# A change to a kernel

A Trainium2 kernel in raw Bass. Each change is traced through the code before it is run; then its result is given, and at the end why.

## The inputs

From the reference program:

~~~python
D_MODEL = 1024
BATCH = 1
SEQ = 128
DEPTH = 2
DEC_BATCH = 1
DEC_SEQ = 128
PAST_LEN = 128
GRID_W = 64
N_EVEN = (DEPTH + 1) // 2
N_ODD = DEPTH // 2
N_MOD = 6
NORM_EPS = 1e-6
HY_W = D_MODEL // 2
HY_ORDER = 2
HY_SHORT = 3
HY_EMB = 33
HY_BANDS = (HY_EMB - 1) // 2
HY_FFN = 64
HY_TARGET = 1e-2
HY_FAST = 0.3
HY_SLOW = 1.5
RW_W = D_MODEL // 2
RW_N = 64
RW_H = RW_W // RW_N
RW_WLORA = 32
RW_ALORA = 32
RW_GLORA = 96
RW_LN_EPS = 64e-5
RW_PROJ = 3 * RW_W + 2 * RW_WLORA + 2 * RW_ALORA + RW_GLORA
P_EVEN = 3 * HY_W + RW_PROJ
GD_H = 8
GD_DK = 128
GD_DV = 128
GD_QK = GD_H * GD_DK
GD_W = GD_H * GD_DV
GD_CONV = 3
GD_CHUNK = 64
P_ODD = 2 * GD_QK + 2 * GD_W + 4 * GD_H
D_FF = 2816
N_EXP = 8
TOP_K = 2
E_FF = 3584
kernel_name = 'hybrid_hyena_rwkv7_gdn_diffusion_step'
~~~

The reference program's inputs, by name, type and shape:

~~~text
x_prompt: float32 [1, 128, 1024]
x_sample: float32 [1, 128, 1024]
state_rwkv: float32 [1, 1, 2, 8, 64, 64]
state_gdn: float32 [1, 1, 2, 8, 128, 128]
c: float32 [1, 1024]
c_ctx: float32 [1024]
ada_w: float32 [2, 1024, 6144]
ada_b: float32 [2, 6144]
norm_mix_g: float32 [2, 1024]
norm_ffn_g: float32 [2, 1024]
final_norm_g: float32 [1024]
e_w_in: float32 [1, 1024, 3296]
e_hy_conv_w: float32 [1, 3, 1536]
e_hy_conv_b: float32 [1, 1536]
e_hf_w1: float32 [1, 33, 64]
e_hf_b1: float32 [1, 64]
e_hf_freq1: float32 [1, 64]
e_hf_w2: float32 [1, 64, 64]
e_hf_b2: float32 [1, 64]
e_hf_freq2: float32 [1, 64]
e_hf_w3: float32 [1, 64, 2048]
e_hy_bias: float32 [1, 2, 512]
e_rw_mu: float32 [1, 1760]
e_rw_w0: float32 [1, 2, 512]
e_rw_w2: float32 [1, 2, 32, 512]
e_rw_a0: float32 [1, 2, 512]
e_rw_a2: float32 [1, 2, 32, 512]
e_rw_g2: float32 [1, 96, 512]
e_rw_kk: float32 [1, 512]
e_rw_ka: float32 [1, 512]
e_rw_rk: float32 [1, 8, 64]
e_rw_ln_w: float32 [1, 512]
e_rw_ln_b: float32 [1, 512]
e_w_out: float32 [1, 1024, 1024]
e_ffn_w_in: float32 [1, 1024, 5632]
e_ffn_w_out: float32 [1, 2816, 1024]
o_w_in: float32 [1, 1024, 4128]
o_conv_w: float32 [1, 3, 3072]
o_A_log: float32 [1, 2, 8]
o_dt_bias: float32 [1, 2, 8]
o_norm_g: float32 [1, 128]
o_w_out: float32 [1, 1024, 1024]
o_router: float32 [1, 1024, 8]
o_moe_w_in: float32 [1, 8, 1024, 7168]
o_moe_w_out: float32 [1, 8, 3584, 1024]
~~~

## The kernel

This version passes the check below. Parts that the changes do not touch are left out, as marked.

~~~python
import math
from contextlib import ExitStack
import numpy as np
import concourse.bass as bass
from concourse import mybir
F32 = mybir.dt.float32
U8 = mybir.dt.uint8
I32 = mybir.dt.int32
ALU = mybir.AluOpType
ACT = mybir.ActivationFunctionType
AX = mybir.AxisListType
P = 128
T = 128
NS = 2
TT = NS * T
# ... lines 16 to 18 left out
RWC = 4
RWN = 64
KAPPA = math.exp(-0.5)
GH = 8
FF = 2816
NE = 8
# ... lines 25 to 31 stand in the diff
ODD_IN_TILES = 9
EXP_TILES = 21
# ... lines 34 to 46 left out
for _name, _k in PARAM_SIZES:
    PCOL[_name] = (_n, _k)
# ... lines 49 to 55 stand in the diff
CCOL = {}
NCONST = []
# ... lines 58 to 63 left out
def constants():
    i = np.arange(P)
    row, col = i[:, None], i[None, :]
# ... lines 67 to 86 left out
    f["reset"] = r
    f["iota"] = np.broadcast_to(col, (P, P))
# ... lines 89 to 94 stand in the diff
    low = np.zeros((LEVELS, P, P), np.float32)
# ... lines 96 to 104 stand in the diff
    an = (np.float32(2.0 * math.pi) * k / T)[:, None].astype(np.float32) * bands[None, :]
    feats = np.concatenate([t[:, None], np.cos(an), -np.sin(an)], -1).astype(np.float32).T.copy()
    deltas = np.abs(np.linspace(math.log(1e-2) / 0.3, math.log(1e-2) / 1.5, 512, dtype=np.float32))
    win = np.exp(-t[:, None] * deltas[None, :]).astype(np.float32)
# ... lines 109 to 113 left out
    tok = np.arange(T)
    rr, cc = (tok // 64).astype(np.float32), (tok % 64).astype(np.float32)
# ... lines 116 to 119 left out
def program(nc, A, O):
    ctx = ExitStack()
    with ctx:
        def sb(name, shape, dt=F32, where=ctx):
            return where.enter_context(nc.sbuf_tensor(name, shape, dt))
        sems = {}
        def sem(name):
            if name not in sems:
                sems[name] = ctx.enter_context(nc.semaphore(name))
            return sems[name]
        class Link:
            def __init__(self, name):
                self.sem, self.n = sem(name), 0
            def __call__(self, eng, ins):
                self.n += 1
                ins.then_inc(self.sem, 1)
                eng.wait_ge(self.sem, self.n)
            def last(self, eng, ins):
                self.n += 1
                ins.then_inc(self.sem, 1)
            def sync(self, eng):
                eng.wait_ge(self.sem, self.n)
        ps = [ctx.enter_context(nc.psum_tensor(f"bank{i}", [P, 512], F32)) for i in range(8)]
        ring = sb("ring", [P, RING, TILE])
# ... lines 144 to 156 stand in the diff
            n = 1
            for k in shape:
                n *= k
            assert floats[0] + n <= ARENA, (floats[0], n, ARENA)
            ap = arena[0:rows, floats[0]:floats[0] + n]
            floats[0] += n
            if len(shape) == 1:
                return ap
            names = "abcd"[:len(shape)]
            return ap.rearrange(f"p ({' '.join(names)}) -> p {' '.join(names)}", **{names[i]: shape[i] for i in range(len(shape))})
# ... lines 167 to 173 left out
        def cc(name):
# ... lines 175 to 182 stand in the diff
        dve_link, act_link, pool_link = Link("dve_link"), Link("act_link"), Link("pool_link")
# ... lines 184 to 189 left out
        def arrived(eng, n):
            eng.wait_ge(s_slot[n % RING], 16 * (n // RING + 1))
# ... lines 192 to 201 left out
        class Norm:
            def __init__(self, sub, sq):
                self.k, self.sub, self.sq = norm_no[0], sub, sq
                norm_no[0] += 1
# ... lines 206 to 216 left out
            def act_root(self, act, bank):
                act.wait_ge(s_ss, self.k + 1)
                nc.scalar.activation(rstd[:], bank[:, 0:TT], ACT.Sqrt, scale=1.0 / D, bias=cc("eps6")).then_inc(s_rt, 1)
# ... lines 220 to 413 left out
        m_u = floats[0]
        pad = take(4, NS, T + 2)
# ... lines 416 to 422 stand in the diff
        s_rwc = sem("rwkv_params_loaded")
        EC = 26
        def projected(eng, m, last, first, before=0):
            if m % 4 == 3 or m == last:
                used(eng, first + m // 4)
            else:
                eng.wait_ge(s_p, before + m - m // 4 + 1)
        with nc.Block() as block:
            @block.sync
            def _(sp):
                sp.dma_start(mask_f, A["masks"]).then_inc(s_par, 16)
                for dst, src in ((lora, A["lora"]), (s0, A["s0rw"])):
                    sp.dma_start(dst, src).then_inc(s_rwc, 16)
# ... lines 436 to 442 left out
            def _(act):
                act.wait_ge(s_pz, 1)
                for m in range(EC):
# ... lines 446 to 448 left out
                    rows = 96 if m == EC - 1 else P
                    src = ps[m % 4][0:rows, 0:TT].rearrange("p (s t) -> p s t", s=NS)
                    nc.scalar.activation(pad[0:rows, m % 4, :, 1:T + 1], src, ACT.Copy).then_inc(s_pad, 1)
# ... lines 452 to 499 left out
        with nc.Block() as block:
# ... lines 501 to 514 left out
            def _(pe):
# ... lines 516 to 520 left out
                for o in range(2):
                    for s in range(NS):
# ... lines 523 to 532 left out
                        nc.tensor.matmul(ps[5][:], cc("dft_s"), vt[:, 0, s, :], start=True, stop=True).then_inc(s_z, 1)
# ... lines 534 to 570 left out
        s_id, s_T, s_U = ([sem(f"{n}{g}") for g in range(2)] for n in ("identity_set", "T_level_done", "U_level_done"))
# ... lines 572 to 635 stand in the diff
        vtok = take(NS, T)
        Q, W = take(TT), take(TT)
# ... lines 638 to 647 stand in the diff
        eh = [take(NS) for _ in range(2)]
        sst = s0
# ... lines 650 to 662 stand in the diff
                                          sem("ln_root_done"))
        s_gg, s_stored = sem("gate_lora_done"), sem("state_stored")
        v3 = lambda ap: ap.rearrange("p (s t) -> p s t", s=NS)
# ... lines 666 to 668 left out
        with nc.Block() as block:
            @block.sync
            def _(sp):
                feed(sp, FIRST["ada1"] + 12)
                sp.wait_ge(s_Y, RWC)
# ... lines 674 to 678 left out
            def _(pool):
                for part in (*bk, s0s[0], AT[0], Ab[0], s0s[1], AT[1], Ab[1]):
                    nc.gpsimd.memset(part, 0.0).then_inc(s_zero, 1)
# ... lines 682 to 688 stand in the diff
                nc.scalar.activation(rwp[0:64, 12, :], rwp[0:64, 12, :], ACT.Tanh).then_inc(s_tanh, 1)
# ... lines 690 to 693 left out
                def key_norm(c):
                    act.wait_ge(s_kss, c + 1)
                    nc.scalar.activation(knm, ps[7][:, 256:512], ACT.Sqrt).then_inc(s_krt, 1)
# ... lines 697 to 699 left out
                def deviation(c):
                    act.wait_ge(s_vr, c + 1)
                    nc.scalar.activation(std, ps[6][:, TT:2 * TT], ACT.Sqrt, scale=1 / 64.0, bias=cc("lneps")).then_inc(s_std, 1)
                key_squares(0)
                key_norm(0)
                for c in range(RWC):
# ... lines 706 to 708 left out
                    nc.scalar.activation(vtok.rearrange("p s t -> p (s t)"), ps[7][:, 256:512], ACT.Copy).then_inc(s_tks, 1)
# ... lines 710 to 719 left out
                    for g in range(2):
                        act.wait_ge(s_Q, 2 * c + g + 1)
                        incl, excl, sign = (Qs[0], Ws[0], -KAPPA) if g == 0 else (Ws[1], Qs[1], KAPPA)
                        nc.scalar.activation(ar[g][:, 0, :], excl, ACT.Exp, scale=sign).then_inc(s_exp, 1)
                        nc.scalar.activation(ar[g][:, 1, :], incl, ACT.Exp, scale=sign).then_inc(s_exp, 1)
                        nc.scalar.activation(sgs[g], incl, ACT.Exp, scale=-sign).then_inc(s_exp, 1)
                        nc.scalar.activation(eh[g], hp[g], ACT.Exp, scale=-KAPPA).then_inc(s_exp, 1)
                    for g in range(2):
# ... lines 728 to 730 left out
                        nc.scalar.activation(bkt[g].rearrange("p a t -> p (a t)"), ps[6][:, TT:2 * TT], ACT.Copy).then_inc(s_tks, 1)
                    if c < RWC - 1:
                        key_squares(c + 1)
                    for l in range(1, LEVELS):
                        inv.act_level(act, c, l)
                        if l == 1 and c < RWC - 1:
                            key_norm(c + 1)
                        if l == 3 and c:
# ... lines 739 to 747 stand in the diff
            def _(pe):
# ... lines 749 to 762 left out
                for c in range(RWC):
                    if c:
                        pe.wait_ge(s_U[1], c * NU[1])
                        pe.wait_ge(s_Ys, c)
                        pe.wait_ge(s_bons, c)
                    pe.wait_ge(s_krt, c + 1)
# ... lines 769 to 778 left out
                    for g in range(2):
# ... lines 780 to 782 left out
                        for G in ada_groups(c, g):
                            pe_ada(pe, G)
                        pe.wait_ge(s_unit, k + 1)
                        pe.wait_ge(s_sg, 4 * (c + 1))
# ... lines 787 to 793 stand in the diff
                            tok = slice(s * T, (s + 1) * T)
# ... lines 795 to 802 stand in the diff
                        pe.wait_ge(s_tks, 3 * c + 1 + g)
                        for i in range(2):
                            for hh in range(2):
                                mm = nc.tensor.matmul(ps[6][:, TT + i * T:TT + (i + 1) * T], bk[hh][:, i, 0:T], ident,
                                                      start=(hh == 0), stop=(hh == 1))
# ... lines 808 to 814 stand in the diff
                            unit_key(c + 1)
                        if l == 2 and c:
# ... lines 817 to 842 stand in the diff
                        s, hh = divmod(q, 2)
                        rows, tok = slice(64 * hh, 64 * hh + 64), slice(s * T, (s + 1) * T)
                        out = ps[6][rows, tok]
                        for g in range(2):
                            nc.tensor.matmul(out, Zs[g][:, q, :], AT[g][:, q, 1, :], start=(g == 0), stop=False)
# ... lines 848 to 868 left out
            def _(dve):
# ... lines 870 to 872 left out
                def unit_key(c):
                    dve.wait_ge(s_krt, c + 1)
# ... lines 875 to 890 left out
                for c in range(RWC):
# ... lines 892 to 912 left out
                    def unit(g):
# ... lines 914 to 924 left out
                        for i, f in enumerate((avs[g], kd)):
                            for hh in range(2):
                                rows = slice(64 * hh, 64 * hh + 64)
                                ins = V.tensor_tensor(bk[hh][rows, i, :], sgs[g][rows], f[rows], ALU.mult)
                                if (i, hh) != (1, 1):
                                    dve_link.last(dve, ins)
                        ins.then_inc(s_unit, 1)
                        if c:
                            dve.wait_ge(s_Y, c)
                        for hh in range(2):
                            rows = slice(64 * hh, 64 * hh + 64)
                            V.tensor_scalar(s0s[g][rows, hh, :], s0[rows, g, c, :], eh[g][rows, 1:2], None, ALU.mult)\
                                .then_inc(s_s0, 1)
                    def select(g):
                        k = 2 * c + g
                        for G in ada_groups(c, g):
                            dve_ada(dve, G)
# ... lines 942 to 944 left out
                        for q in range(4):
                            V.copy_predicated(AT[g][:, q].rearrange("p (i a) t -> p i a t", i=2),
# ... lines 947 to 957 stand in the diff
                    sums(1)
# ... lines 959 to 968 left out
                    for l in range(1, LEVELS):
                        inv.dve_level(dve, c, l)
                        if l == 1 and c < RWC - 1:
                            unit_key(c + 1)
                        if l == 2 and c:
# ... lines 974 to 982 stand in the diff
                        dve.wait_ge(s_S, 2 * c + g + 1)
                        for hh in range(2):
                            rows = slice(64 * hh, 64 * hh + 64)
                            ins = V.tensor_scalar(sst[rows, g, c, :], ps[2 + g][rows, 64 * hh:64 * hh + 64],
                                                  eh[g][rows, 0:1], None, ALU.mult)
                        ins.then_inc(s_Ss, 1)
# ... lines 989 to 1125 left out
        with nc.Block() as block:
# ... lines 1127 to 1217 left out
            def _(dve):
# ... lines 1219 to 1255 left out
                dve_link(dve, V.tensor_copy(Gp, ps[5][:, 0:32].rearrange("p (d s h) -> p s d h", d=2, s=2)))
# ... lines 1257 to 1263 stand in the diff
        Dg = [take(4, T) for _ in range(2)]
        Rh = [take(4, T) for _ in range(2)]
# ... lines 1266 to 1275 left out
        s_df, s_gam, s_er, s_gm, s_qd = (sem("decay_args_ready"), sem("decays5_done"), sem("row_exps_done"),
# ... lines 1277 to 1284 stand in the diff
        NORM_LEVEL = 2
        router = arena[:, ARENA - DC * NE:].rearrange("p (j e) -> p j e", j=DC)
        assert floats[0] <= ARENA - DC * NE
        PAIRS = GH // 2
        BT_BANK, AT_BANK = (6, 5), (7, 3)
        with nc.Block() as block:
            @block.sync
            def _(sp):
                for i in range(PAIRS):
                    if i:
                        sp.wait_ge(s_O5, i)
# ... lines 1296 to 1299 left out
                    sp.wait_ge(s_sts, i + 1)
# ... lines 1301 to 1303 left out
            def _(pool):
# ... lines 1305 to 1312 stand in the diff
                        pool.wait_ge(s_gam, k + 1)
                        nc.gpsimd.affine_select(out=Dg[g], in_=Dg[g], pattern=[[0, 4], [1 if g == 0 else -1, T]],
# ... lines 1315 to 1319 left out
            def _(act):
                def root(i):
# ... lines 1322 to 1324 left out
                    nc.scalar.activation(rsg, ps[6][:], ACT.Sqrt, scale=1.0 / P, bias=cc("eps6")).then_inc(s_rt6, 1)
# ... lines 1326 to 1332 stand in the diff
                        act.wait_ge(s_df, k + 1)
                        nc.scalar.activation(Dg[g], Dg[g], ACT.Exp).then_inc(s_gam, 1)
                        act.wait_ge(s_row, k + 1)
                        if i:
                            act.wait_ge(s_O5, i)
                        nc.scalar.activation(qd[g].rearrange("p h t -> p (h t)"), ps[2 + g][:, TT:2 * TT], ACT.Exp)\
                            .then_inc(s_er, 1)
                    for g in range(2):
                        act.wait_ge(s_At, 2 * i + g + 1)
                        nc.scalar.activation(Dg[g].rearrange("p q t -> p (q t)"), ps[AT_BANK[g]][:], ACT.Copy).then_inc(s_ats, 1)
                    for l in range(1, LEVELS):
# ... lines 1344 to 1352 stand in the diff
                    act.wait_ge(s_Os, i + 1)
# ... lines 1354 to 1356 left out
            def _(pe):
                tri = [cc("tri_f"), cc("tri_b")]
                def sum_squares(i):
                    pe.wait_ge(s_sq6, i + 1)
# ... lines 1361 to 1367 stand in the diff
                    for hh in range(2):
                        h = 2 * i + hh
                        for s in range(NS):
                            tok = slice(s * T, (s + 1) * T)
                            mm = nc.tensor.matmul(ps[hh][:, s * TT:(s + 1) * TT].rearrange("p (a t) -> p a t", a=2),
                                                  qkv[:, GH + h, tok], qkv[:, h:h + GH + 1:GH, tok], start=True, stop=True)
                    mm.then_inc(s_kq, 1)
                    for g in range(2):
                        for q in range(4):
                            s, hh = divmod(q, 2)
                            col = gg[:, s, 8 * g + 2 * i + hh:8 * g + 2 * i + hh + 1].broadcast_to([P, P])
# ... lines 1379 to 1393 left out
                    if i:
                        pe.wait_ge(s_Os, i)
                        pe.wait_ge(s_sts, i)
                    pe.wait_ge(s_ke, i + 1)
# ... lines 1398 to 1403 left out
                    pe.wait_ge(s_R, 2 * i + 2)
                    for g in range(2):
                        pe.wait_ge(s_A, 2 * i + g + 1)
                        for q in range(4):
# ... lines 1408 to 1424 stand in the diff
                    for hh in range(2):
                        for s in range(NS):
                            q = 2 * s + hh
                            out = ps[6][:, hh * TT + s * T:hh * TT + (s + 1) * T]
# ... lines 1429 to 1440 stand in the diff
            def _(dve):
# ... lines 1442 to 1449 left out
                for i in range(PAIRS):
                    h0 = 2 * i
                    for g in range(2):
                        k = 2 * i + g
                        dve.wait_ge(s_row, k + 1)
                        for q in range(4):
                            s, hh = divmod(q, 2)
                            ins = V.tensor_scalar(Dg[g][:, q], ps[2 + g][:, q * T:(q + 1) * T],
                                                  Gp[:, s, 8 * g + h0 + hh:8 * g + h0 + hh + 1], 0.0, ALU.subtract, ALU.min)
                        ins.then_inc(s_df, 1)
                    dve.wait_ge(s_vk, 2 * i + 2)
                    for g in range(2):
                        for hh in range(2):
                            c = 8 * g + h0 + hh
                            ins = V.tensor_scalar(kend[g][:, hh], ps[5][:, hh * T:(hh + 1) * T], eE[:, c:c + 1], None, ALU.mult)
                    ins.then_inc(s_ke, 1)
                    dve.wait_ge(s_vt5, i + 1)
                    dve.wait_ge(s_ks, i + 1)
                    for g in range(2):
# ... lines 1469 to 1472 left out
                        for q in range(4):
                            s, hh = divmod(q, 2)
                            c = 8 * g + h0 + hh
                            ins = V.tensor_scalar(Rh[g][:, q], Rh[1][:, q] if s == 0 else Rh[g][:, q], beta[:, s, c:c + 1],
                                                  None, ALU.mult)
                        ins.then_inc(s_R, 1)
# ... lines 1479 to 1481 left out
                    for g in range(2):
# ... lines 1483 to 1489 left out
                        for hh in range(2):
                            kq = ps[hh][:].rearrange("p (s a t) -> p s a t", s=2, a=2)
                            d = Dg[g][:, hh:4:2]
                            ins = V.tensor_tensor(d, kq[:, :, 1], d, ALU.mult)
                        ins.then_inc(s_bt, 1)
                    for g in range(2):
                        dve.wait_ge(s_btt, 2 * i + g + 1)
                        for q in range(4):
                            s, hh = divmod(q, 2)
                            c = 8 * g + h0 + hh
                            ins = V.scalar_tensor_tensor(Am[g][:, q], ps[BT_BANK[g]][:, q * T:(q + 1) * T], nbe[:, s, c:c + 1],
                                                         selm[:, 4 + g, :], ALU.mult, ALU.mult)
                        ins.then_inc(s_A, 1)
# ... lines 1503 to 1514 stand in the diff
                dve_link.sync(dve)
        WIDE, MID, HALF = T, 3 * T // 4, T // 2
# ... lines 1517 to 1533 left out
        L, cnt, wd, sel = take(NS, NE), take(NS, NE), take(NS, NE), take(NS, NE)
# ... lines 1535 to 1539 left out
        tok, tokr, toks = take(NE), take(NE), take(NE)
# ... lines 1541 to 1662 left out
        floats[0] = m_experts
# ... lines 1664 to 1674 left out
            def __init__(self, caps, pos, at, base, slot, used, signals):
                self.caps, self.pos, self.at, self.base, self.slot, self.used = caps, pos, at, base, slot, used
                (self.P, self.Pw, self.gat, self.hA, self.sil, self.act, self.tr, self.aT, self.Ct, self.C, self.ye, self.sc,
                 self.acc) = signals
# ... lines 1679 to 2002 left out
    table, masks, feats, window, posT = constants()
# ... lines 2004 to 2082 left out
~~~

## The check

Each version is built for the chip and then run in the instruction-level simulator with its race detector on. The run must end, and the outputs must be finite and agree with the reference within bounds. A version can fail by a data race, a semaphore race, a deadlock, NaN or inf, wrong values, a read of memory that it has not written, or a refusal by the build. The simulator fills memory that was never written with NaN and refuses most reads of bytes that still belong to an earlier tile.

## Change 1, to the kernel above

~~~diff
--- before.py
+++ after.py
@@ -25,7 +25,9 @@
 EFF = 3584
 RING = 7
 TILE = 4096
-LEVELS = 7
+LEVELS = 6
+HB64 = P // 2
+NMASK = 2 * LEVELS * HB64 + 6 * P + 2 * HB64
 EVEN_IN_TILES = 7
 FFN_IN_TILES = 11
 FFN_OUT_TILES = 6
@@ -49,7 +51,7 @@
     _n += _k
 NPARAM = _n
 CONST_SIZES = [[("ident", 128), ("ones", 128), ("bones", 128), ("reset", 256), ("iota", 128),
-                ("eps6", 1), ("lneps", 1), ("one", 1), ("tie", 64)],
+                ("eps6", 1), ("lneps", 1), ("one", 1), ("tie", 64), ("eye64", 64)],
                [("dft_c", 128), ("dft_s", 128), ("inv_c", 128), ("inv_s", 128)],
                [("tri_f", 128), ("tri_b", 128), ("tri_sf", 128), ("tri_sb", 128), ("incl_f", 128), ("incl_b", 128),
                 ("strict_f", 128), ("strict_b", 128)]]
@@ -89,6 +91,7 @@
     f["eps6"] = np.full((P, 1), 1e-6)
     f["lneps"] = np.full((P, 1), 64e-5)
     f["one"] = np.ones((P, 1))
+    f["eye64"] = (row % 64 == col[:, 0:64])
     e = np.arange(8)
     f["tie"] = np.broadcast_to((e[None, :] < e[:, None]).reshape(1, 64), (P, 64))
     table = [np.concatenate([np.asarray(f[n], np.float32).reshape(P, k) for n, k in g], 1) for g in CONST_SIZES]
@@ -96,9 +99,11 @@
     for l in range(LEVELS):
         b = 1 << l
         low[l] = ((row // b) % 2 == 1) & (col // b == row // b - 1)
-    lev = np.concatenate([low.transpose(1, 0, 2), low.transpose(2, 0, 1)], 1).reshape(P, -1)
+    def compact(m):
+        return np.concatenate([m[..., 0:64, 0:64], m[..., 64:P, 64:P]], -2)
+    lev = np.concatenate([compact(low).transpose(1, 0, 2), compact(low.transpose(0, 2, 1)).transpose(1, 0, 2)], 1).reshape(P, -1)
     sel = np.concatenate([row < col, row <= col, row > col, row >= col, col < row, col > row], 1).astype(np.float32)
-    masks = np.concatenate([lev, sel], 1)
+    masks = np.concatenate([lev, sel, compact((col < row) + 0.0), compact((col > row) + 0.0)], 1).astype(np.float32)
     k = np.arange(T, dtype=np.float32)
     t = (k / np.float32(T - 1)).astype(np.float32)
     bands = np.linspace(1e-4, 15, 16, dtype=np.float32)
@@ -144,13 +149,13 @@
         xT = sb("xT", [P, DC, TT])
         par = sb("par", [P, NPARAM])
         con0 = sb("con0", [P, NCONST[0]])
-        masks = sb("masks", [P, 2 * LEVELS * P + 6 * P], U8)
+        masks = sb("masks", [P, NMASK], U8)
         mod = sb("mod", [P, 2, 48, 2])
         scl = sb("scl", [P, 4, DC, 2])
         rstd = sb("rstd", [P, TT])
         silc = sb("silc", [P, DC, 32])
         ARENA = (nc.SBUF_PARTITION_SIZE_BYTES - 16384 - 768 - 4 * (RING * TILE + DC * TT + NPARAM + NCONST[0] + 192 + 64 + TT + 256)
-                 - 2 * LEVELS * P - 6 * P) // 4 // 8 * 8
+                 - NMASK) // 4 // 8 * 8
         arena = sb("arena", [P, ARENA])
         floats = [0]
         def take(*shape, rows=P):
@@ -175,8 +180,10 @@
             g, o, k = CCOL[name]
             return cons[g][:, o:o + k]
         ident, ones, bones = cc("ident"), cc("ones"), cc("bones")
-        lvl = masks[:, 0:2 * LEVELS * P].rearrange("p (u l t) -> p u l t", u=2, l=LEVELS)
-        selm = masks[:, 2 * LEVELS * P:].rearrange("p (k t) -> p k t", k=6)
+        n_lvl = 2 * LEVELS * HB64
+        lvl = masks[:, 0:n_lvl].rearrange("p (u l t) -> p u l t", u=2, l=LEVELS)
+        selm = masks[:, n_lvl:n_lvl + 6 * P].rearrange("p (k t) -> p k t", k=6)
+        selc = masks[:, n_lvl + 6 * P:].rearrange("p (k t) -> p k t", k=2)
         s_const = sem("const_loaded")
         s_slot = [sem(f"slot{i}_loaded") for i in range(RING)]
         s_used = sem("tiles_used")
@@ -416,7 +423,7 @@
         tmp = take(2, NS, T)
         mus = take(2, 14)
         s_p, s_pad, s_pz, s_pc = sem("proj_done"), sem("proj_padded"), sem("pads_zeroed"), sem("pad_consumed")
-        mask_f = take(2 * LEVELS * P + 6 * P)
+        mask_f = take(NMASK)
         lora = arena[:, ARENA - 1024:ARENA - 512]
         s0 = arena[:, ARENA - 512:].rearrange("p (g c v) -> p g c v", g=2, c=4)
         assert floats[0] <= ARENA - 1024
@@ -572,64 +579,113 @@
         s_X, s_Xs, s_TX, s_XU = ([sem(f"{n}{g}") for g in range(2)] for n in ("AT_done", "AT_copied", "TAT_done", "TATt_done"))
         NT, NU = (LEVELS - 1, LEVELS), (LEVELS, LEVELS - 1)
         NTX, NXU = (LEVELS - 2, LEVELS - 1), (LEVELS - 1, LEVELS - 2)
+        blk = lambda h: slice(HB64 * h, HB64 * h + HB64)
+        s_Z, s_Zs = ([sem(f"{n}{g}") for g in range(2)] for n in ("solved", "solution_copied"))
         class Inversion:
-            def __init__(self):
-                self.T = [take(4, T) for _ in range(2)]
-                self.U = [take(4, T) for _ in range(2)]
-                self.X = [take(4, T) for _ in range(2)]
+            def __init__(self, n):
+                self.n = n
+                self.T = [take(4, HB64) for _ in range(2)]
+                self.U = [take(4, HB64) for _ in range(2)]
+                self.X = [take(4, HB64) for _ in range(2)]
+                self.H = [take(4, n)] * 2
+                self.Z = [take(4, n) for _ in range(2)]
                 self.final = [self.U[0], self.T[1]]
             def pool_reset(self, pool, g):
-                eye = ident.unsqueeze(1).broadcast_to([P, 4, T])
+                eye = cc("eye64").unsqueeze(1).broadcast_to([P, 4, HB64])
                 nc.gpsimd.tensor_copy(self.T[g], eye).then_inc(s_id[g], 1)
                 nc.gpsimd.tensor_copy(self.U[g], eye).then_inc(s_id[g], 1)
-            def level_mask(self, upper, l):
-                return lvl[:, upper, l, :].unsqueeze(1).broadcast_to([P, 4, T])
+            def level_mask(self, upper, l, rows=slice(0, P)):
+                return lvl[rows, upper, l, :].unsqueeze(1).broadcast_to([rows.stop - rows.start, 4, HB64])
             def dve_first(self, dve, r, g, low, up):
                 dve.wait_ge(s_id[g], 2 * (r + 1))
-                nc.vector.copy_predicated(self.T[g], self.level_mask(0, 0), low).then_inc(s_T[g], 1)
-                nc.vector.copy_predicated(self.U[g], self.level_mask(1, 0), up).then_inc(s_U[g], 1)
+                for dst, src, upper, done in ((self.T[g], low, 0, s_T[g]), (self.U[g], up, 1, s_U[g])):
+                    for rows, part in src:
+                        ins = nc.vector.copy_predicated(dst[rows], self.level_mask(upper, 0, rows), part)
+                    ins.then_inc(done, 1)
             def pe_level(self, pe, r, l, up):
                 for g in range(2):
                     pe.wait_ge(s_T[g], r * NT[g] + l)
                     for q in range(4):
-                        mm = nc.tensor.matmul(ps[g][:, q * T:(q + 1) * T], up[g][:, q], self.T[g][:, q], start=True, stop=True)
+                        for h in range(2):
+                            mm = nc.tensor.matmul(ps[g][blk(h), q * HB64:(q + 1) * HB64], up(g, q, h), self.T[g][blk(h), q],
+                                                  start=True, stop=True, tile_position=(HB64 * h, HB64 * h))
                     mm.then_inc(s_X[g], 1)
                 for g in range(2):
                     pe.wait_ge(s_U[g], r * NU[g] + l)
                     pe.wait_ge(s_Xs[g], r * (LEVELS - 1) + l)
                     if l < LEVELS - 1 or g == 1:
                         for q in range(4):
-                            mm = nc.tensor.matmul(ps[2 + g][:, q * T:(q + 1) * T], self.U[g][:, q], self.X[g][:, q],
-                                                  start=True, stop=True)
+                            for h in range(2):
+                                mm = nc.tensor.matmul(ps[2 + g][blk(h), q * HB64:(q + 1) * HB64], self.U[g][blk(h), q],
+                                                      self.X[g][blk(h), q], start=True, stop=True, tile_position=(HB64 * h, HB64 * h))
                         mm.then_inc(s_TX[g], 1)
                     if l < LEVELS - 1 or g == 0:
                         for q in range(4):
-                            mm = nc.tensor.matmul(ps[4 + g][:, q * T:(q + 1) * T], self.X[g][:, q], self.U[g][:, q],
-                                                  start=True, stop=True)
+                            for h in range(2):
+                                mm = nc.tensor.matmul(ps[4 + g][blk(h), q * HB64:(q + 1) * HB64], self.X[g][blk(h), q],
+                                                      self.U[g][blk(h), q], start=True, stop=True, tile_position=(HB64 * h, HB64 * h))
                         mm.then_inc(s_XU[g], 1)
             def act_level(self, act, r, l):
                 for g in range(2):
                     act.wait_ge(s_X[g], r * (LEVELS - 1) + l)
-                    nc.scalar.activation(self.X[g].rearrange("p q t -> p (q t)"), ps[g][:], ACT.Copy).then_inc(s_Xs[g], 1)
+                    nc.scalar.activation(self.X[g].rearrange("p q t -> p (q t)"), ps[g][:, 0:4 * HB64], ACT.Copy).then_inc(s_Xs[g], 1)
             def dve_level(self, dve, r, l):
                 for g in range(2):
                     if l < LEVELS - 1 or g == 1:
                         dve.wait_ge(s_TX[g], r * NTX[g] + l)
                         dve.wait_ge(s_T[g], r * NT[g] + l)
                         nc.vector.copy_predicated(self.T[g], self.level_mask(0, l),
-                                                  ps[2 + g][:].rearrange("p (q t) -> p q t", q=4)).then_inc(s_T[g], 1)
+                                                  ps[2 + g][:, 0:4 * HB64].rearrange("p (q t) -> p q t", q=4)).then_inc(s_T[g], 1)
                     if l < LEVELS - 1 or g == 0:
                         dve.wait_ge(s_XU[g], r * NXU[g] + l)
                         dve.wait_ge(s_U[g], r * NU[g] + l)
                         nc.vector.copy_predicated(self.U[g], self.level_mask(1, l),
-                                                  ps[4 + g][:].rearrange("p (q t) -> p q t", q=4)).then_inc(s_U[g], 1)
-            def pe_final(self, pe, r, g):
-                pe.wait_ge(s_U[0] if g == 0 else s_T[1], (r + 1) * LEVELS)
+                                                  ps[4 + g][:, 0:4 * HB64].rearrange("p (q t) -> p q t", q=4)).then_inc(s_U[g], 1)
+            def pe_solve(self, pe, r, rhs, rhs_ready, lower):
+                n = self.n
+                for g in range(2):
+                    pe.wait_ge(s_U[0] if g == 0 else s_T[1], (r + 1) * LEVELS)
+                    rhs_ready(g)
+                    for q in range(4):
+                        for h in range(2):
+                            mm = nc.tensor.matmul(ps[g][blk(h), q * n:(q + 1) * n], self.final[g][blk(h), q], rhs[g][blk(h), q],
+                                                  start=(q == 0), stop=False, tile_position=(HB64 * h, HB64 * h), skip_group_check=True)
+                    mm.then_inc(s_Z[g], 1)
+                for g in range(2):
+                    a, b = g, 1 - g
+                    pe.wait_ge(s_Zs[g], 3 * r + 1)
+                    for q in range(4):
+                        mm = nc.tensor.matmul(ps[2 + g][blk(b), q * n:(q + 1) * n], lower[g][blk(a), q, blk(b)], self.Z[g][blk(a), q],
+                                              start=True, stop=True, tile_position=(HB64 * a, HB64 * b))
+                    mm.then_inc(s_Z[g], 1)
+                for g in range(2):
+                    b = 1 - g
+                    pe.wait_ge(s_Zs[g], 3 * r + 2)
+                    for q in range(4):
+                        mm = nc.tensor.matmul(ps[g][blk(b), q * n:(q + 1) * n], self.final[g][blk(b), q], self.H[g][blk(b), q],
+                                              start=False, stop=True, tile_position=(HB64 * b, HB64 * b), skip_group_check=True)
+                    mm.then_inc(s_Z[g], 1)
+            def solution_part(self, eng, r, g, k):
+                rows = blk(g if k == 0 else 1 - g)
+                dst = (self.H if k == 1 else self.Z)[g][rows].rearrange("p q v -> p (q v)")
+                eng.wait_ge(s_Z[g], 3 * r + k + 1)
+                return dst, ps[2 + g if k == 1 else g][rows, 0:4 * self.n]
+            def act_solve(self, act, r):
+                for k in range(3):
+                    dst, src = self.solution_part(act, r, 0, k)
+                    nc.scalar.activation(dst, src, ACT.Copy).then_inc(s_Zs[0], 1)
+            def dve_solve(self, dve, r):
+                for k in range(3):
+                    dst, src = self.solution_part(dve, r, 1, k)
+                    nc.vector.tensor_copy(dst, src).then_inc(s_Zs[1], 1)
+            def solved(self, eng, r):
+                for g in range(2):
+                    eng.wait_ge(s_Zs[g], 3 * r)
         drop(m_rw)
         m_keep = floats[0]
-        inv = Inversion()
+        inv = Inversion(RWN)
         AT = [take(4, 4, T) for _ in range(2)]
-        Ab = [take(4, T) for _ in range(2)]
+        Ab = [take(4, HB64) for _ in range(2)]
         ar = [take(2, TT) for _ in range(2)]
         bk = [take(2, TT) for _ in range(2)]
         bkt = [take(2, T) for _ in range(2)]
@@ -638,10 +694,10 @@
         sg, av, kd = take(TT), take(TT), take(TT)
         kk, ksq, knm = take(TT), Q, W
         bon = take(TT)
-        Gs = [inv.X[g][:, 0:2, :].rearrange("p a (b v) -> p (a b) v", b=2) for g in range(2)]
-        Zs = [inv.X[g][:, 2:4, :].rearrange("p a (b v) -> p (a b) v", b=2) for g in range(2)]
-        half = lambda x, i: x[:, 2 * i:2 * i + 2, :].rearrange("p a t -> p (a t)")
-        sgs, avs, Qs, Ws = ([sg, half(inv.X[0], 0)], [av, half(inv.X[0], 1)], [Q, half(inv.X[1], 0)], [W, half(inv.X[1], 1)])
+        Gs, Zs = [take(4, RWN) for _ in range(2)], inv.Z
+        sgs, avs = ([x, G.rearrange("p q v -> p (q v)")] for x, G in ((sg, Gs[0]), (av, Gs[1])))
+        Qs, Ws = [Q, take(TT)], [W, take(TT)]
+        assert floats[0] + TT + 4 * NS <= ARENA - 1024
         LORA_BANK = [[(6, 0), (4, TT)], [(5, TT), (0, 0)]]
         s0s = [take(2, RWN) for _ in range(2)]
         hp = [take(NS) for _ in range(2)]
@@ -650,13 +706,14 @@
         y4 = yT[:, 4:8, :].rearrange("p c t -> p (c t)")
         g2 = AT[1].rearrange("p q k t -> p (q k t)")[0:96, 0:512]
         ybuf, std = Q, W
+        RHS_LEVEL = 3
         s_zero = sem("scores_zeroed")
         s_kr, s_ksq, s_kss, s_krt = sem("kk_raw_ready"), sem("kk_squared"), sem("kk_sumsq_done"), sem("kk_root_done")
         s_tanh, s_sigg = sem("lora_tanh_done"), sem("lora_gate_done")
         s_lor, s_sg, s_Q, s_exp, s_unit = (sem("lora_done"), sem("sigmoids_done"), sem("decay_sums_ready"),
                                            sem("decays_ready"), sem("unit_ready"))
         s_gen, s_sel, s_tk, s_tks = sem("scores_done"), sem("scores_masked"), sem("tok_major_done"), sem("tok_major_copied")
-        s_G, s_Gs, s_Z, s_Zs = sem("rhs_done"), sem("rhs_copied"), sem("solved"), sem("solution_copied")
+        s_G, s_Gs = sem("rhs_done"), sem("rhs_copied")
         s_Y, s_Ys, s_S, s_Ss = sem("rw_out_done"), sem("rw_out_copied"), sem("rw_state_done"), sem("rw_state_copied")
         s_s0, s_bon, s_bss, s_bons = sem("s0_scaled"), sem("bonus_arg_ready"), sem("bonus_sum_done"), sem("bonus_ready")
         s_mn, s_yc, s_ysq, s_vr, s_std = (sem("ln_mean_done"), sem("ln_centred"), sem("ln_squared"), sem("ln_var_done"),
@@ -682,7 +739,7 @@
                 for c in range(RWC):
                     for g in range(2):
                         if c:
-                            pool.wait_ge(s_Z, 2 * c)
+                            pool.wait_ge(s_Z[g], 3 * c)
                         inv.pool_reset(pool, g)
             @block.scalar
             def _(act):
@@ -739,9 +796,12 @@
                             square(c - 1)
                         if l == 4 and c:
                             deviation(c - 1)
-                    for g in range(2):
-                        act.wait_ge(s_G, 2 * c + g + 1)
-                        nc.scalar.activation(Gs[g].rearrange("p q v -> p (q v)"), ps[g][:, 0:TT], ACT.Copy).then_inc(s_Gs, 1)
+                        if l == RHS_LEVEL:
+                            act.wait_ge(s_G, 2 * c + 2)
+                            for g in range(2):
+                                nc.scalar.activation(Gs[g].rearrange("p q v -> p (q v)"), ps[7][:, g * TT:(g + 1) * TT], ACT.Copy)\
+                                    .then_inc(s_Gs, 1)
+                    inv.act_solve(act, c)
                 square(RWC - 1)
                 deviation(RWC - 1)
             @block.tensor
@@ -787,7 +847,7 @@
                         if k:
                             pe.wait_ge(s_sel, 6 * k)
                         if c and g == 0:
-                            pe.wait_ge(s_Zs, 2 * c)
+                            inv.solved(pe, c)
                             pe.wait_ge(s_Ss, 2 * c)
                         for q in range(4):
                             s, hh = divmod(q, 2)
@@ -795,8 +855,10 @@
                             for i in range(2):
                                 nc.tensor.matmul(ps[q][:, i * TT:(i + 1) * TT].rearrange("p (a t) -> p a t", a=2),
                                                  bk[hh][:, i, tok], ar[g][:, :, tok], start=True, stop=True)
-                            mm = nc.tensor.matmul(ps[4 + hh][:, s * T:(s + 1) * T], ar[g][:, 0, tok], bk[hh][:, 0, tok],
-                                                  start=True, stop=True)
+                            for h in range(2):
+                                part = slice(s * T + HB64 * h, s * T + HB64 * h + HB64)
+                                mm = nc.tensor.matmul(ps[4 + hh][blk(h), s * HB64:(s + 1) * HB64], ar[g][:, 0, part], bk[hh][:, 0, part],
+                                                      start=True, stop=True, tile_position=(0, HB64 * h))
                         mm.then_inc(s_gen, 1)
                         for G in ada_groups(c, g):
                             pe_ada_t(pe, G, adac3)
@@ -808,7 +870,7 @@
                         mm.then_inc(s_tk, 1)
                     pe.wait_ge(s_tks, 3 * c + 3)
                     pe.wait_ge(s_sel, 6 * (2 * c + 2))
-                    up = [AT[0][:, :, 0, :], Ab[1]]
+                    up = lambda g, q, h: AT[0][blk(h), q, 0, blk(h)] if g == 0 else Ab[1][blk(h), q]
                     for l in range(1, LEVELS):
                         inv.pe_level(pe, c, l, up)
                         if l == 1 and c < RWC - 1:
@@ -817,26 +879,23 @@
                             mean(c - 1)
                         if l == 3 and c:
                             variance(c - 1)
-                    for g in range(2):
-                        if g == 0:
-                            pe.wait_ge(s_s0, 4 * c + 4)
-                        for s in range(NS):
-                            if s:
-                                nc.tensor.matmul(ps[g][:, T:2 * T].rearrange("p (h v) -> p h v", h=2), ar[g][:, 0, T:TT],
-                                                 s0s[g], start=True, stop=False)
-                            for hh in range(2):
-                                q = 2 * s + hh
-                                mm = nc.tensor.matmul(ps[g][:, q * RWN:(q + 1) * RWN], AT[g][:, q, 2, :],
-                                                      vtok[:, s, 64 * hh:64 * hh + 64], start=(s == 0), stop=(s == 0 or hh == 1))
-                        mm.then_inc(s_G, 1)
-                    for g in range(2):
-                        inv.pe_final(pe, c, g)
-                        pe.wait_ge(s_Gs, 2 * c + g + 1)
-                        for q in range(4):
-                            mm = nc.tensor.matmul(ps[g][:, TT + q * RWN:TT + (q + 1) * RWN], inv.final[g][:, q], Gs[g][:, q, :],
-                                                  start=True, stop=True)
-                        mm.then_inc(s_Z, 1)
-                    pe.wait_ge(s_Zs, 2 * c + 2)
+                        if l == RHS_LEVEL:
+                            for g in range(2):
+                                if g == 0:
+                                    pe.wait_ge(s_s0, 4 * c + 4)
+                                    if c < RWC - 1:
+                                        pe.wait_ge(s_krt, c + 2)
+                                for s in range(NS):
+                                    if s:
+                                        nc.tensor.matmul(ps[7][:, g * TT + T:(g + 1) * TT].rearrange("p (h v) -> p h v", h=2), ar[g][:, 0, T:TT],
+                                                         s0s[g], start=True, stop=False)
+                                    for hh in range(2):
+                                        q = 2 * s + hh
+                                        mm = nc.tensor.matmul(ps[7][:, g * TT + q * RWN:g * TT + (q + 1) * RWN], AT[g][:, q, 2, :],
+                                                              vtok[:, s, 64 * hh:64 * hh + 64], start=(s == 0), stop=(s == 0 or hh == 1))
+                                mm.then_inc(s_G, 1)
+                    inv.pe_solve(pe, c, Gs, lambda g: pe.wait_ge(s_Gs, 2 * c + g + 1), [AT[g][:, :, 0, :] for g in range(2)])
+                    inv.solved(pe, c + 1)
                     if c:
                         pe.wait_ge(s_std, c)
                     for q in range(4):
@@ -947,11 +1006,13 @@
                                               selm[:, 2 * g:2 * g + 2, :].unsqueeze(1).broadcast_to([P, 2, 2, T]),
                                               ps[q][:].rearrange("p (i a t) -> p i a t", i=2, a=2)).then_inc(s_sel, 1)
                         for hh in range(2):
-                            V.copy_predicated(Ab[g][:, hh:4:2, :], selm[:, 4 + g, :].unsqueeze(1).broadcast_to([P, 2, T]),
-                                              v3(ps[4 + hh][:, 0:TT])).then_inc(s_sel, 1)
+                            V.copy_predicated(Ab[g][:, hh:4:2, :], selc[:, g, :].unsqueeze(1).broadcast_to([P, 2, HB64]),
+                                              v3(ps[4 + hh][:, 0:T])).then_inc(s_sel, 1)
                     def first(g):
                         dve.wait_ge(s_sel, 6 * (2 * c + g + 1))
-                        low, up = (Ab[0], AT[0][:, :, 0, :]) if g == 0 else (AT[1][:, :, 0, :], Ab[1])
+                        diag = [(blk(h), AT[g][blk(h), :, 0, blk(h)]) for h in range(2)]
+                        whole = [(slice(0, P), Ab[g])]
+                        low, up = (whole, diag) if g == 0 else (diag, whole)
                         inv.dve_first(dve, c, g, low, up)
                     sums(0)
                     unit(0)
@@ -974,9 +1035,7 @@
                             centre(c - 1)
                         if l == 4 and c:
                             norm(c - 1)
-                    for g in range(2):
-                        dve.wait_ge(s_Z, 2 * c + g + 1)
-                        V.tensor_copy(Zs[g].rearrange("p q v -> p (q v)"), ps[g][:, TT:2 * TT]).then_inc(s_Zs, 1)
+                    inv.dve_solve(dve, c)
                     dve.wait_ge(s_Y, c + 1)
                     V.tensor_copy(yT[:, 4 + c, :], ps[6][:, 0:TT]).then_inc(s_Ys, 1)
                     for g in range(2):
@@ -1257,7 +1316,7 @@
                 dve_link(dve, V.tensor_scalar(eG, eG, -1.0, None, ALU.mult))
         drop(m_gd)
         m_inv = floats[0]
-        inv = Inversion()
+        inv = Inversion(T)
         m_qk = floats[0]
         QK = [take(4, T) for _ in range(2)]
         Am = [take(4, T) for _ in range(2)]
@@ -1277,8 +1336,8 @@
                                          sem("decays_masked"), sem("q_decayed"))
         s_bt, s_btt, s_A, s_At, s_ats = (sem("kk_scores_ready"), sem("kk_transposed"), sem("A_ready"), sem("A_transposed"),
                                          sem("At_copied"))
-        s_ke, s_R, s_V, s_Vs, s_O5, s_Os, s_S5, s_sts = (
-            sem("k_end_ready"), sem("rhs5_ready"), sem("values_done"), sem("values_copied"), sem("out5_done"),
+        s_ke, s_R, s_O5, s_Os, s_S5, s_sts = (
+            sem("k_end_ready"), sem("rhs5_ready"), sem("out5_done"),
             sem("out5_copied"), sem("state5_done"), sem("state5_copied"))
         s_sq6, s_ss6, s_rt6 = sem("o_squared"), sem("o_sumsq_done"), sem("o_root_done")
         s_nm = sem("o_scaled")
@@ -1305,8 +1364,7 @@
                 for i in range(PAIRS):
                     for g in range(2):
                         if i:
-                            pool.wait_ge(s_V, 2 * i)
-                            pool.wait_ge(s_Z, 2 * RWC)
+                            pool.wait_ge(s_Z[g], 3 * (RWC + i))
                         inv.pool_reset(pool, g)
                     for g in range(2):
                         k = 2 * i + g
@@ -1326,7 +1384,7 @@
                 for i in range(PAIRS):
                     act.wait_ge(s_vk, 2 * i + 1)
                     if i:
-                        act.wait_ge(s_V, 2 * i)
+                        act.wait_ge(s_Z[1], 3 * (RWC + i) - 2)
                     nc.scalar.activation(Rh[1].rearrange("p q v -> p (q v)"), ps[4][:], ACT.Copy).then_inc(s_vt5, 1)
                     for g in range(2):
                         k = 2 * i + g
@@ -1344,9 +1402,7 @@
                         inv.act_level(act, RWC + i, l)
                         if l == NORM_LEVEL and i:
                             root(i - 1)
-                    for g in range(2):
-                        act.wait_ge(s_V, 2 * i + g + 1)
-                        nc.scalar.activation(inv.X[g].rearrange("p q v -> p (q v)"), ps[g][:], ACT.Copy).then_inc(s_Vs, 1)
+                    inv.act_solve(act, RWC + i)
                     act.wait_ge(s_O5, i + 1)
                     nc.scalar.activation(qkv[:, 2 * i:2 * i + 2, :].rearrange("p h t -> p (h t)"), ps[6][:], ACT.Copy)\
                         .then_inc(s_Os, 1)
@@ -1361,7 +1417,7 @@
                     nc.tensor.matmul(ps[6][:], ones, sqg, start=True, stop=True).then_inc(s_ss6, 1)
                 for i in range(PAIRS):
                     if i:
-                        pe.wait_ge(s_Vs, 2 * i)
+                        inv.solved(pe, RWC + i)
                         pe.wait_ge(s_U[1], (RWC + i) * NU[1])
                         pe.wait_ge(s_T[1], (RWC + i) * NT[1])
                         pe.wait_ge(s_U[0], (RWC + i) * NU[0])
@@ -1408,17 +1464,13 @@
                             mm = nc.tensor.transpose(ps[AT_BANK[g]][:, q * T:(q + 1) * T], Am[g][:, q], ident)
                         mm.then_inc(s_At, 1)
                     pe.wait_ge(s_ats, 2 * i + 1)
-                    up = [Dg[0], Am[1]]
+                    up = lambda g, q, h: (Dg[0] if g == 0 else Am[1])[blk(h), q, blk(h)]
                     for l in range(1, LEVELS):
                         inv.pe_level(pe, RWC + i, l, up)
                         if l == NORM_LEVEL and i:
                             sum_squares(i - 1)
-                    for g in range(2):
-                        inv.pe_final(pe, RWC + i, g)
-                        for q in range(4):
-                            mm = nc.tensor.matmul(ps[g][:, q * T:(q + 1) * T], inv.final[g][:, q], Rh[g][:, q], start=True, stop=True)
-                        mm.then_inc(s_V, 1)
-                    pe.wait_ge(s_Vs, 2 * i + 2)
+                    inv.pe_solve(pe, RWC + i, Rh, lambda g: None, Dg)
+                    inv.solved(pe, RWC + i + 1)
                     pe.wait_ge(s_qd, 2 * i + 2)
                     if i:
                         pe.wait_ge(s_rt6, i)
@@ -1429,12 +1481,12 @@
                             for g in range(2):
                                 if s:
                                     nc.tensor.matmul(out, S0[:, hh, g], qd[g][:, hh], start=(g == 0), stop=False)
-                                mm = nc.tensor.matmul(out, inv.X[g][:, q], QK[g][:, q], start=(g == 0 and s == 0), stop=(g == 1))
+                                mm = nc.tensor.matmul(out, inv.Z[g][:, q], QK[g][:, q], start=(g == 0 and s == 0), stop=(g == 1))
                     mm.then_inc(s_O5, 1)
                     for hh in range(2):
                         for g in range(2):
                             mm = nc.tensor.matmul(ps[7][:, (2 * hh + g) * T:(2 * hh + g + 1) * T], kend[g][:, hh],
-                                                  inv.X[g][:, hh], start=True, stop=True)
+                                                  inv.Z[g][:, hh], start=True, stop=True)
                     mm.then_inc(s_S5, 1)
                 sum_squares(PAIRS - 1)
             @block.vector
@@ -1503,12 +1555,14 @@
                     dve.wait_ge(s_A, 2 * i + 2)
                     for g in range(2):
                         dve.wait_ge(s_ats, 2 * i + g + 1)
-                        low, up = (Am[0], Dg[0]) if g == 0 else (Dg[1], Am[1])
+                        low, up = ([(blk(h), m[blk(h), :, blk(h)]) for h in range(2)]
+                                   for m in ((Am[0], Dg[0]) if g == 0 else (Dg[1], Am[1])))
                         inv.dve_first(dve, RWC + i, g, low, up)
                     for l in range(1, LEVELS):
                         inv.dve_level(dve, RWC + i, l)
                         if l == NORM_LEVEL and i:
                             norm(i - 1)
+                    inv.dve_solve(dve, RWC + i)
                     dve.wait_ge(s_S5, i + 1)
                     V.tensor_copy(sto.rearrange("p h d t -> p (h d t)"), ps[7][:]).then_inc(s_sts, 1)
                 norm(PAIRS - 1)
~~~

### Trace

1. Hunks in order.
- LEVELS goes from 7 to 6; HB64=64; NMASK=2·6·64+768+128=1664. New constant `eye64` (64 columns in con0).
- `compact` keeps the two diagonal 64×64 blocks; `masks`, `mask_f`, `lvl` are resized, `selm` keeps its size and `selc` is new.
- `Inversion(n)`: T, U, X shrink to [4,64]; H is one shared buffer and Z is new. Levels run on 64-row tiles. `pe_solve`, `act_solve`, `dve_solve` replace `pe_final` and its copies. s_Z, s_Zs become lists.
- RWKV: Ab is compact; Gs, Qs[1], Ws[1] get their own space; the right side moves to bank 7 at level 3.
- Delta part: s_V and s_Vs go; Z replaces X as the solution.

2. Masks. `lev` is [128, 6+6, 64], 768 columns. `sel` adds 768 and the two strict compacts 128, so 1664 matches NMASK. `selc[0]` is col<row and `selc[1]` col>row, as selm 4 and 5 were. `row % 64 == col[:, 0:64]` gives [128,64], an identity for each block.

3. Space. Masks shrink from 2560 to 1664 bytes (224 floats) and con0 grows 64 floats, so ARENA gains 160 floats up to rounding. RWKV: inversion 3072 → 1536+256+512=2304; Ab 1024 → 512; Gs adds 512, Qs/Ws 512. Net change −256. The delta inversion is 1536+512+1024=3072, unchanged. The new assert covers s0s (256 floats) and hp, eh (8), exactly TT+4·NS.

4. Level counts. `dve_first` adds one to s_T and s_U. Levels 1 to 4 add to all and level 5 only to T[1] and U[0]. Per round T[0]=5, T[1]=6, U[0]=6, U[1]=5, equal to NT=(5,6), NU=(6,5). TX gives 4 and 5, XU 5 and 4, X 5. All waits fit at r=0, r=3 and r=7.

5. Does `dve_first` publish a half too early? Only the second part carries the increment. VectorE is strict FIFO, both copies go down one queue, and the increment rides on the later one; `ins.then_inc(s_R, 1)` after a loop of four writes uses the same form. Source, mask and destination start at the same partition, 0 or 64.

6. Compact Ab. `ps[4 + hh][blk(h), s*64...]` is ar over `part` times bk over `part`, K=128, tile (0,64h). Both h halves are written before `s_gen`. The read `ps[4 + hh][:, 0:T]` as [2,64] matches `Ab[g][:, hh:4:2, :]`.

7. Algebra. A level gives T·low·T with a plus sign, so the inverse is (I−low)^-1. Then Z_b = inv_b(rhs_b + low_ba Z_a). For g=0, a=0, b=1 and the stationary operand must be low_ba transposed, the upper block [0,1]: `lower[0]` is AT[0] plane 0, which `low, up` had as up. For g=1, a=1, b=0 and AT[1] plane 0 holds the lower factor, the transpose of up. In the delta part Dg[0] is up and Dg[1] is low, so `Dg` fits too. The final matrices are U[0] and T[1], transposes as lhsT needs.

8. PSUM bits in `pe_solve`. q=0 starts for h=0 and then h=1. Does the second start wipe the first? The Trainium skill's PSUM page puts the zero region at the bank times the 32-partition quadrants written; the halves are quadrants 0-1 and 2-3, so no. For q=1..3 the bits are clear and the write overwrites. Stage 3 with start=False finds the bits set on blk(b) and adds. Stage 2 writes bank 2+g, another bank. Reading blk(a) before the group's stop is a synchronised read, which that page allows; `skip_group_check=True` is given for these matmuls.

9. Bank timing in the solve. Stage 1 writes banks 0 and 1, after `s_Xs` at level 5 of both groups. Bank 2's last level reader is T[0] at level 4, waited by `s_T[0]` at level 5; bank 3's is T[1] at level 5, waited by `(r + 1) * LEVELS`. Stage 2 needs s_Zs=3r+1, stage 3 needs 3r+2; ACT handles only g=0 and DVE only g=1, three increments each. Diagonal row tiles write different quadrants of a bank, so that page's row-tile collision (same bank and quadrant) is not met.

10. H is shared. g=0 writes and reads rows 64-127, g=1 rows 0-63. Disjoint, and each half is written at k=1 before stage 3 reads it. Z gets rows blk(g) at k=0 and the rest at k=2.

11. Bank 7. Right half: key_norm(c+1) reads 256:512, closed by `s_krt, c + 2` for c<3; at c=3 the last shown reader is the vtok copy, closed by `s_tks, 3*c+3`. Left half: mean and bonus banks are left out. If mean uses it, variance(c−1) precedes the right side at l=3 and should follow the centring by its names; that wait is not printed. The earlier bonus is covered by `pe.wait_ge(s_bons, c)`. Where this round's bonus sum runs is not printed and stays unjudged. The Gs read is waited by `s_Gs` before the solve.

12. Deadlock at level 3? ACT does act_level(3) and its normalisation work, then waits `s_G` 2c+2. PE reaches that after pe_level(3), needing X copies ACT has already made, s_s0 from DVE's earlier unit, and s_krt from ACT's level 1. DVE's centring precedes, at level 2. No cycle appears.

13. Aliases. sgs[1] is Gs[0], avs[1] is Gs[1]. ACT overwrites Gs only after s_G, which follows `s_s0, 4*c+4`, issued by DVE after unit(1)'s products. The next round's ACT writes come after act_solve saw s_Z[0]=3c+3, issued after both stage-1 reads. DVE is likewise behind s_Z[1]=3c+3. This holds for each c.

14. Reset and delta reuse. Pool waits `s_Z[g]` 3c or 3(RWC+i), past stage 3, the last reader of final[g]. Rh[1]'s rewrite waits 3(RWC+i)−2 = 3(RWC+i−1)+1, its stage-1 reads. Dg is now read at stage 2; DVE rewrites it only after dve_solve saw stage 3. Dg[1] is ready because dve_first(1) waited `s_ats` 2i+2 before s_T[1]. Output and state matmuls follow `inv.solved(pe, RWC + i + 1)`.

15. Weighing. No printed line gives a fault. The riskiest new access is the accumulation into `ps[g][blk(b)]` after a partial read, closed by the quadrant-separated start at q==0 and `s_Zs[g], 3 * r + 2`; next is bank 7's left half, partly unseen. Forecast: the version should pass.

Verdict before the run: it passes the check (chance of passing: 80 in 100).

### Result

The version passed the check. It also gave the right result on a Trainium2 chip.

## Why change 1 passed

A near version failed with a data race:

~~~text
RaceCondition: Single-core race (core 0)
READ(arena) without proper synchronization with prior op WRITE(arena) which is Pool instruction #10, but this READ is only synchronized with Pool instructions through #7.
Prior Instruction I-1429 :  PL Memset out=[dt.float32@arena_set+18944:[[19920, 128], [1, 128]]] mode=Const constant=0  update:S[scores_zeroed]++1
Current Instruction I-1728 :  PE Matmult out=[dt.float32@bank6_set:[[512, 128], [1, 256]]] in=[dt.float32@arena_set+3072:[[19920, 32], [1, 256]], dt.float32@arena_set+18896:[[19920, 32], [1, 128]]] start_tensor_calc=True stop_tensor_calc=True tile_size=(32, 128) tile_position=(0, 0) 
~~~

From that version to this one:

~~~diff
--- before.py
+++ after.py
@@ -588,5 +588,5 @@
                 self.U = [take(4, HB64) for _ in range(2)]
                 self.X = [take(4, HB64) for _ in range(2)]
-                self.H = [take(4, n) for _ in range(2)]
+                self.H = [take(4, n)] * 2
                 self.Z = [take(4, n) for _ in range(2)]
                 self.final = [self.U[0], self.T[1]]
@@ -696,5 +696,7 @@
         bon = take(TT)
         Gs, Zs = [take(4, RWN) for _ in range(2)], inv.Z
-        sgs, avs, Qs, Ws = [sg, take(TT)], [av, take(TT)], [Q, take(TT)], [W, take(TT)]
+        sgs, avs = ([x, G.rearrange("p q v -> p (q v)")] for x, G in ((sg, Gs[0]), (av, Gs[1])))
+        Qs, Ws = [Q, take(TT)], [W, take(TT)]
+        assert floats[0] + TT + 4 * NS <= ARENA - 1024
         LORA_BANK = [[(6, 0), (4, TT)], [(5, TT), (0, 0)]]
         s0s = [take(2, RWN) for _ in range(2)]
@@ -796,6 +798,6 @@
                             deviation(c - 1)
                         if l == RHS_LEVEL:
+                            act.wait_ge(s_G, 2 * c + 2)
                             for g in range(2):
-                                act.wait_ge(s_G, 2 * c + g + 1)
                                 nc.scalar.activation(Gs[g].rearrange("p q v -> p (q v)"), ps[7][:, g * TT:(g + 1) * TT], ACT.Copy)\
                                     .then_inc(s_Gs, 1)
~~~

The tightest place is the arena's tail. `lora = arena[:, ARENA - 1024:ARENA - 512]` shares the arena with scratch handed out by `take`, whose own check stops only at `ARENA`. The new `assert floats[0] + TT + 4 * NS <= ARENA - 1024` keeps `s0s`, `hp` and `eh` below `lora`.

The message's row step is 19920, so `lora` starts at 18896. PE read 18896 to 19023 there, while the Pool memset wrote 18944 to 19071. Its 128 floats and `scores_zeroed` point to one of `s0s`; the message does not say which. PE was synchronised with Pool only through #7, the memset being #10.

The near version took a second H (256 floats) and separate sgs[1] and avs[1] (512), 768 more. Without them the same memset starts at 18176. Even if that is `s0s[0]`, the tail ends at 18440, 456 floats below `lora`. The memset needs no order with the `lora` read because the bytes are disjoint. That rule comes from the message and the code.

The third hunk closes another hazard, shown by no run: after 2c+1, ACT could read bank 7's left half while PE wrote its right half. The PSUM page counts that as a collision; `act.wait_ge(s_G, 2 * c + 2)` prevents it.

The trace in hindsight. Step 3 decided it: the net change of −256 floats and the assert's exact cover of `s0s`, `hp` and `eh` recount correctly. It did not say that `lora` lies beyond that limit, or that unordered Pool memsets make the limit matter. Step 15 ranked the PSUM accumulation as riskiest instead. Step 12 used `s_G` 2c+2 for deadlock only and passed over the bank 7 collision that wait prevents. Step 11 rested on left-out lines for the mean and bonus matmuls, and said so; step 13's alias closure also leans on parts of `unit` that are not printed. The pass settles step 11's doubt for the checker, and the correct chip run is separate evidence on the chip.

To carry over. When a change resizes scratch that shares an arena with fixed tail regions, add up the offsets against the lowest live tail region, not only against the arena's end. When several results are packed into one PSUM bank and the same quadrants, check that the copy of the first waits for the writes of the others, or that those writes wait for the copy.
